# A change to a kernel

A Trainium2 kernel in Tile for eight cores. Each change is traced through the code before it is run; then its result is given, and at the end why.

## The inputs

From the reference program:

~~~python
D_MODEL = 1024
BATCH = 1
SEQ = 512
DEPTH = 1
CHUNK = 64
POOL_WINDOWS = (2, 4, 8, 16)
POOL_GROUPS = len(POOL_WINDOWS)
D_POOL = D_MODEL // 2
POOL_GC = D_POOL // POOL_GROUPS
RWKV_HEAD = 64
D_RWKV = D_MODEL
RWKV_HEADS = D_RWKV // RWKV_HEAD
D_DECAY_LORA = 64
D_AAA_LORA = 64
D_GATE_LORA = 160
D_FF = 4 * D_MODEL
N_BRANCH = 2
D_SHIFTED = 3 * D_RWKV + D_DECAY_LORA + D_AAA_LORA + D_GATE_LORA
D_IN = D_POOL + D_SHIFTED + N_BRANCH * D_MODEL
SHIFT_SPLITS = (D_RWKV, 2 * D_RWKV, 3 * D_RWKV, 3 * D_RWKV + D_DECAY_LORA,
                3 * D_RWKV + D_DECAY_LORA + D_AAA_LORA)
ALPHA = (2 * DEPTH) ** 0.25
BETA = (8 * DEPTH) ** -0.25
LN_EPS = 1e-5
GN_EPS = 64e-5
kernel_name = "hybrid_pool_rwkv7_adaln_deepnorm"
_drawn_inputs = setup_float32
def setup_float32(seed: int = 0) -> dict:
    key = jax.random.key(0)
    ks = jax.random.split(key, 28)
    L = DEPTH
    def nrm(k, shape, scale):
        return jax.random.normal(k, shape, jnp.float32) * scale
    return {
        "x": nrm(ks[0], (BATCH, SEQ, D_MODEL), 1.0),
        "c": nrm(ks[1], (BATCH, D_MODEL), 1.0),
        "w_ada": nrm(ks[2], (L, D_MODEL, 6 * D_MODEL), 0.5 * D_MODEL ** -0.5),
        "b_ada": nrm(ks[3], (L, 6 * D_MODEL), 0.02),
        "w_in": nrm(ks[4], (L, D_MODEL, D_IN), D_MODEL ** -0.5),
        "mu_shift": jax.random.uniform(ks[5], (L, D_SHIFTED), jnp.float32),
        "pool_mix": nrm(ks[6], (L, POOL_GROUPS, POOL_GC, POOL_GC), POOL_GC ** -0.5),
        "pool_scale": 1.0 + nrm(ks[7], (L, D_POOL), 0.1),
        "w_pool_up": nrm(ks[8], (L, D_POOL, D_MODEL), D_POOL ** -0.5),
        "w0": jax.random.uniform(ks[9], (L, D_RWKV), jnp.float32, -4.0, 1.0),
        "w_decay_up": nrm(ks[10], (L, D_DECAY_LORA, D_RWKV), 0.5 * D_DECAY_LORA ** -0.5),
        "a0": nrm(ks[11], (L, D_RWKV), 0.5),
        "w_aaa_up": nrm(ks[12], (L, D_AAA_LORA, D_RWKV), 0.5 * D_AAA_LORA ** -0.5),
        "w_gate_up": nrm(ks[13], (L, D_GATE_LORA, D_RWKV), D_GATE_LORA ** -0.5),
        "k_k": 0.85 + nrm(ks[14], (L, D_RWKV), 0.05),
        "k_a": 1.0 + nrm(ks[15], (L, D_RWKV), 0.05),
        "r_k": nrm(ks[16], (L, RWKV_HEADS, RWKV_HEAD), 0.1),
        "gn_g": 1.0 + nrm(ks[17], (L, D_RWKV), 0.05),
        "gn_b": nrm(ks[18], (L, D_RWKV), 0.02),
        "w_rwkv_up": nrm(ks[19], (L, D_RWKV, D_MODEL), D_RWKV ** -0.5),
        "w_out": nrm(ks[20], (L, D_MODEL, D_MODEL), BETA * D_MODEL ** -0.5),
        "ln1_g": 1.0 + nrm(ks[21], (L, D_MODEL), 0.05),
        "ln1_b": nrm(ks[22], (L, D_MODEL), 0.02),
        "w_ff1": nrm(ks[23], (L, D_MODEL, D_FF), D_MODEL ** -0.5),
        "w_ff2": nrm(ks[24], (L, D_FF, D_MODEL), BETA * D_FF ** -0.5),
        "ln2_g": 1.0 + nrm(ks[25], (L, D_MODEL), 0.05),
        "ln2_b": nrm(ks[26], (L, D_MODEL), 0.02),
    }
def setup_float32(seed=0):
    import zlib
    import numpy as np
    out = dict(_drawn_inputs(seed))
    spreads = {}
    factors = {'w_decay_up': 5.059,
     'k_k': 8.0,
     'k_a': 5.424,
     'gn_g': 7.825,
     'gn_b': 28.394,
     'ln1_b': 2.713,
     'ln2_b': 2.806,
     'pool_scale': 3.348}
    for name, (base, spread) in spreads.items():
        noise = np.random.default_rng([zlib.crc32(name.encode()), seed]).standard_normal(out[name].shape)
        drawn = base * np.exp(spread * noise) if base else spread * noise
        out[name] = __import__('jax').numpy.asarray(drawn.astype(out[name].dtype))
    for name, factor in factors.items():
        out[name] = (out[name] * factor).astype(out[name].dtype)
    return out
def setup_inputs():
    return {k: jnp.asarray(v).astype(jnp.bfloat16) for k, v in setup_float32(0).items()}
~~~

## The kernel

This version passes the check below. Parts that the changes do not touch are left out, as marked.

~~~python
import math
import numpy as np
import concourse.bass as bass
import concourse.tile as tile
from concourse import mybir
from concourse.libnrt import PhysicalAddress, logical_to_physical_core_id
from concourse.kernels.custom_comms.operand import get_peer_info
AF = mybir.ActivationFunctionType
ALU = mybir.AluOpType
BF = mybir.dt.bfloat16
F32 = mybir.dt.float32
AX = ("core_a", "core_b", "hbm")
GROUPS = [list(range(8))]
ALPHA = 2.0 ** 0.25
LN_EPS = 1e-5
GN_EPS = 64e-5
E05 = math.exp(-0.5)
NBIAS = 8
def input_shard_spec():
    return {
        "c": (None, AX),
        "w_ada": (None, AX, None),
        "w0": (None, AX), "a0": (None, AX), "k_k": (None, AX), "k_a": (None, AX),
        "r_k": (None, AX, None), "gn_g": (None, AX), "gn_b": (None, AX),
        "w_decay_up": (None, None, AX), "w_aaa_up": (None, None, AX), "w_gate_up": (None, None, AX),
        "w_ff1": (None, None, AX), "w_ff2": (None, AX, None),
    }
# ... lines 28 to 50 left out
    def __init__(self, t, q):
        self.t, self.q = t, q
    def __getitem__(self, parts):
        return self.t[parts, self.q, :]
class _Ordered:
    def __init__(self, tc, eng):
        self.tc, self.eng, self.on, self.last = tc, eng, False, None
    def __getattr__(self, name):
        f = getattr(self.eng, name)
        def call(*a, **k):
            r = f(*a, **k)
            if self.on and hasattr(r, "ins"):
                if self.last is not None:
                    self.tc.add_manual_dep(r.ins, self.last.ins.name, mybir.DependencyInfo(mybir.DependencyClass.NoSync, mybir.DependencyReason.DATA), reason="issue order")
                self.last = r
            return r
        return call
def kernel(tc, ins, outs):
# ... lines 69 to 86 left out
    SY = nc.sync
    V, S_, T_, P_ = (_Ordered(tc, e) for e in (nc.vector, nc.scalar, nc.tensor, nc.gpsimd))
    def ordered(on):
        for e in (V, S_, T_):
            e.on = on
    from contextlib import ExitStack
    with tc.sbuf_pool(name="keep", bufs=1) as keep, tc.psum_pool(name="ps", bufs=1) as pp:
# ... lines 94 to 96 left out
        def sb(shape, dt=BF, tag=None, bufs=1):
            cnt[0] += 1
            if tag:
                return cur[0].tile(shape, dt, name=f"t{cnt[0]}", tag=tag, bufs=bufs)
            return cur[0].tile(shape, dt, name=f"t{cnt[0]}")
        def kp(shape, dt=BF):
            cnt[0] += 1
            return keep.tile(shape, dt, name=f"k{cnt[0]}")
        def ps(shape, dt=F32):
            cnt[0] += 1
            return pp.tile(shape, dt, name=f"p{cnt[0]}", tag="ps", bufs=8)
        def const(val):
            t = kp([128, 1], F32)
            P_.memset(t[:], val)
            return t
        pid_s = SY.partition_id()
        pid_a = nc.scalar.partition_id()
        def after(d, *gates):
            for g in gates:
                if g is not None:
                    tc.add_manual_dep(d.ins, g.ins.name, mybir.DependencyInfo(mybir.DependencyClass.Sync, mybir.DependencyReason.DATA), reason="load order")
            return d
# ... lines 119 to 145 left out
        wkvr = sb([128, 3, 8, 128], tag="wp1")
        wk, wv, wr = (wkvr[:, i] for i in range(3))
        wda = sb([128, 128])
        NCB = 512 + 8 * 64 + 128
# ... lines 150 to 161 left out
        def loads1(gate):
            def ld(**kw):
                return after(SY.dma_start(**kw), gate)
            ld(out=wlo[:, 5:8, 0:288], in_=lo_src[:, 5:8])
            ld(out=wk, in_=dcols(512 + 1024))
        def loads1b(gate):
            def ld(**kw):
                return after(SY.dma_start(**kw), gate)
            ld(out=wda[0:64, :], in_=ins["w_decay_up"][0])
            ld(out=wda[64:128, :], in_=ins["w_aaa_up"][0])
            ld(out=cb[:, 0:128], in_=t_cb[:, 0:128])
        def loads2(gate):
            hist = [None, None, None]
            def ld(**kw):
                d = after(SY.dma_start(**kw), gate, hist[-3])
                hist.append(d)
            def small(**kw):
                after(SY.dma_start(**kw), gate)
# ... lines 180 to 182 left out
            small(out=wg[0:32, 1, :], in_=ins["w_gate_up"][0][128:160])
            ld(out=wr, in_=dcols(512))
            ld(out=wgt[:, 0], in_=dcols(3872))
            small(out=win_[:].rearrange("p a b c -> p (a b c)"), in_=t_win[bass.ds(pid_s * 80, 80), :])
# ... lines 187 to 209 left out
        def gather(dst, src, pattern, rearr=False):
            with tc.collective(replica_groups=GROUPS, shared_outs=[dst], sems=1) as cc:
                (r,) = cc.sems
                if rearr:
                    inc = cc.remote_dma_broadcast_einops(dst, src, remote_sem=r, rearrange=pattern)
                else:
                    inc = cc.remote_dma_broadcast_einops(dst, src, remote_sem=r, repeat=pattern)
                cc.wait_inc(r, inc, acquire=[dst])
        S_.preload_act_table_set("sigmoid_and_others")
# ... lines 219 to 228 left out
        def modpart(wcol, n):
            p = ps([128, 512])
            for j in range(n):
                T_.matmul(p[:, j:j + 1], lhsT=wcol(j), rhs=cond[:], start=True, stop=True)
            part = sb([128, n], F32)
            loads1(V.tensor_copy(part[:], p[:, 0:n]))
            allp = sb([128, 8, n], F32)
            gather(allp[:], part[:], "R p f -> S p R f")
            return allp
        def modsum(allp, n):
            tot = sb([128, n], F32)
            V.tensor_reduce(out=tot[:], in_=allp[:].rearrange("p r j -> p j r"), axis=mybir.AxisListType.X, op=ALU.add)
            return tot
# ... lines 242 to 244 left out
        BY_ACT = (3, 6, 7)
        BY_DVE = (0, 1, 2, 4, 5)
# ... lines 247 to 273 left out
        def own(b, act):
            if act:
                return S_.activation(hmod[:, b, :], pxo(b), AF.Identity, bias=sh1[:, b:b + 1], scale=sc1[:, b:b + 1])
            else:
                V.tensor_scalar(out=hmod[:, b, :], in0=pxo(b), scalar1=sc1[:, b:b + 1], scalar2=sh1[:, b:b + 1], op0=ALU.mult, op1=ALU.add)
# ... lines 279 to 281 left out
        loa12 = sb([128, 8, 2, 64])
        front = tc.collective(replica_groups=GROUPS, shared_outs=[hTh[0][:], hTh[1][:], loa0[:], loa12[:]], sems=4)
        cc = front.__enter__()
        incs = [cc.remote_dma_broadcast_einops(hTh[i][:].rearrange("p r k t -> p r (k t)"), hmod[:, i * 4:i * 4 + 4, :].rearrange("p k t -> p (k t)"),
                                               remote_sem=cc.sems[i], repeat="R p f -> S p R f") for i in range(2)]
        cc.wait_inc(cc.sems[0], incs[0], acquire=[hTh[0][:]])
        V.tensor_tensor(out=hh[:], in0=pxh[:], in1=bc16(sc1[:]), op=ALU.mult)
        S_.copy(hown[:, :, 16:80], hmod[:])
# ... lines 290 to 294 left out
        def xo_evac():
            S_.activation(xo[:, 0:3], pxoh[0][:, 0:3], AF.Copy, scale=ALPHA)
            S_.activation(xo[:, 4:6], pxoh[0][:, 3:5], AF.Copy, scale=ALPHA)
            S_.activation(xo[:, 3:4], pxoh[1][:, 0:1], AF.Copy, scale=ALPHA)
            S_.activation(xo[:, 6:8], pxoh[1][:, 1:3], AF.Copy, scale=ALPHA)
# ... lines 300 to 322 left out
        V.tensor_tensor(out=kk2[:], in0=col(5), in1=col(5), op=ALU.mult)
        inc = cc.remote_dma_broadcast_einops(loa0[:], lo0[:], remote_sem=cc.sems[2], repeat="R p f -> S p R f")
        cc.wait_inc(cc.sems[1], incs[1], acquire=[hTh[1][:]])
        hist, ld = loads2(g_lo)
        cc.wait_inc(cc.sems[2], inc, acquire=[loa0[:]])
        inc2 = cc.remote_dma_broadcast_einops(loa12[:].rearrange("p r m t -> p r (m t)"), lo12[:].rearrange("p a b -> p (a b)"), remote_sem=cc.sems[3], repeat="R p f -> S p R f")
        cc.wait_inc(cc.sems[3], inc2, acquire=[loa12[:]])
        front.__exit__(None, None, None)
        HF = (0, 1)
        smask = sb([128, 4, 64], F32)
        P_.memset(smask[:], 1.0)
        P_.memset(smask[:, :, 0:1], 0.0)
        def proj(w, hf, ks=range(8), p=None):
            p = ps([128, 256]) if p is None else p
            for k in ks:
                T_.matmul(p[:], lhsT=w[:, k, :], rhs=hTh[k // 4][:, hf * 4:hf * 4 + 4, k % 4, :], start=k == 0, stop=k == 7)
            return p
        flp = lambda t: t.rearrange("p a b -> p (a b)")
        fl = lambda t: t[:].rearrange("p a b -> p (a b)")
        half = lambda dt=BF, tag=None: sb([128, 4, 64], dt, tag=tag)
        hsl = lambda hf: slice(hf * 256, hf * 256 + 256)
        VEC = lambda n, dt=BF, tag=None: [[half(dt, tag and f"{tag}{i}{f}") for f in HF] for i in range(n)]
        tA, tB = sb([128, 513], F32), sb([128, 513], F32)
        for t in (tA, tB):
            P_.memset(t[:, 0:1], 0.0)
        def shift_s(p, t, i, hf):
            S_.activation(t[:, 1 + 256 * hf:257 + 256 * hf], p[:], AF.Copy, scale=col(i))
        def shift_all(p, t, i):
            S_.activation(t[:, 1:513], p[:], AF.Copy, scale=col(i))
        def shift_v(p, t, i, hf, o):
            V.scalar_tensor_tensor(out=fl(o), in0=p, scalar=omu[:, i:i + 1], in1=t[:, hsl(hf)], op0=ALU.mult, op1=ALU.add)
        ksq, kk, km, rinv, rim = VEC(5, tag="sv")
        k0, v0, r0, sa, k2, E3, kkn, at, bn, bt, kt, rt, bp, kq, dP = VEC(15)
        sgz, L = VEC(2, F32)
        E1 = [sb([128, 4, 65]) for _ in HF]
# ... lines 358 to 364 left out
        mm = sb([128, 4, 64])
        sigq = []
        def gates_gen():
            for s in range(2):
                for hf in HF:
                    p = ps([128, 256])
                    for i in range(4):
                        proj(wgt[:, s], hf, range(2 * i, 2 * i + 2), p)
                        if i < 3:
                            yield
                    def ev(p=p, s=s, hf=hf):
                        x = sb([128, 256], F32, tag="gx", bufs=4)
                        V.tensor_scalar(out=x[:], in0=p[:], scalar1=-80.0, scalar2=None, op0=ALU.max)
                        sigq.append(lambda: S_.activation(x[:], x[:], AF.Exp, scale=-1.0))
                        sigq.append(lambda: S_.activation(x[:], x[:], AF.Ln, bias=c_one[:]))
                        sigq.append(lambda: S_.activation(gsd[:, hf * 4:hf * 4 + 4, s, :], x[:].rearrange("p (a b) -> p a b", b=64), AF.Exp, scale=-1.0))
                    yield ev
        gates = gates_gen()
        def sig(n=1):
            for _ in range(n):
                if sigq:
                    sigq.pop(0)()
        def fill_gates(n=1, hold=False):
            for _ in range(n):
                ev = next(gates, None)
                if ev and not hold:
                    ev()
            return ev
        def prod(hf, n):
            if n == 1:
                V.scalar_tensor_tensor(out=fl(kkn[hf]), in0=fl(rinv[hf]), scalar=1e12, in1=fl(kk[hf]), op0=ALU.min, op1=ALU.mult)
            elif n == 2:
                V.tensor_tensor(out=fl(bn[hf]), in0=fl(kkn[hf]), in1=fl(sa[hf]), op=ALU.mult)
            elif n == 3:
                V.tensor_tensor(out=bt[hf][:], in0=bn[hf][:], in1=E3[hf][:], op=ALU.mult)
            else:
                V.tensor_tensor(out=at[hf][:], in0=kkn[hf][:], in1=E1[hf][:, :, 0:64], op=ALU.mult)
        gs = sb([128, 512])
        def gate(pg, f):
            T_.matmul(pg[:, hsl(f)], lhsT=wg[:, 0, :], rhs=loa12[:, f * 4:f * 4 + 4, 0, :], start=True, stop=False)
            T_.matmul(pg[:, hsl(f)], lhsT=wg[0:32, 1, :], rhs=loa12[0:32, f * 4:f * 4 + 4, 1, :], start=False, stop=True)
        pk = [proj(wk, hf, range(4)) for hf in HF]
        pz = [ps([128, 256]) for _ in HF]
        pa = [ps([128, 256]) for _ in HF]
# ... lines 409 to 412 left out
        for hf in HF:
            proj(wk, hf, range(4, 8), pk[hf])
        for hf in HF:
            S_.activation(fl(sgz[hf]), pz[hf][:], AF.Sigmoid, bias=col(3))
        for hf in HF:
            S_.activation(fl(sa[hf]), pa[hf][:], AF.Sigmoid, bias=col(4))
            if hf == 0:
                shift_s(pk[1], tA, 1, 1)
        S_.preload_act_table_set("natural_log_exp_and_others")
        pn = [ps([128, 256]) for _ in HF]
        V.tensor_scalar(out=tA[:, 1:257], in0=pk[0][:], scalar1=col(1), scalar2=None, op0=ALU.mult)
        for hf in HF:
            shift_v(pk[hf][:], tA, 1, hf, k0[hf])
        for hf in HF:
            V.scalar_tensor_tensor(out=fl(ksq[hf]), in0=fl(k0[hf]), scalar=kk2[:], in1=fl(k0[hf]), op0=ALU.mult, op1=ALU.mult)
        for hf in HF:
            V.tensor_tensor_scan(out=fl(L[hf]), data0=fl(smask), data1=fl(sgz[hf]), initial=0.0, op0=ALU.mult, op1=ALU.add)
        pv, pr = ps([128, 512]), ps([128, 512])
        proj(wv, 0, p=pv[:, hsl(0)])
        for hf in HF:
            T_.matmul(pn[hf][:], lhsT=ones_h, rhs=fl(ksq[hf]), start=True, stop=True)
        proj(wv, 1, p=pv[:, hsl(1)])
        for hf in HF:
            P_.tensor_scalar(out=fl(kk[hf]), in0=fl(k0[hf]), scalar1=col(5), scalar2=None, op0=ALU.mult)
# ... lines 437 to 440 left out
        for f in HF:
            gate(pg, f)
        proj(wr, 0, p=pr[:, hsl(0)])
        lnn = [sb([128, 256], F32, tag="sh", bufs=3) for _ in HF]
        def a_ln(hf):
            S_.activation(lnn[hf][:], pn[hf][:], AF.Ln, bias=c_nb[:], scale=2.0 ** 30)
        def a_rinv(hf):
            S_.activation(fl(rinv[hf]), lnn[hf][:], AF.Exp, bias=c_15[:], scale=-0.5)
        def a_e1(hf):
            return S_.activation(E1[hf][:, :, 1:65], L[hf][:], AF.Exp, scale=-E05)
        def a_e3(hf):
            S_.activation(fl(E3[hf]), fl(L[hf]), AF.Exp, scale=E05)
# ... lines 453 to 459 left out
        a_e3(1)
        shift_all(pv, tB, 2)
        for n in (1, 2, 4, 3):
            prod(0, n)
# ... lines 464 to 477 left out
            yield
            p = ps([128, 4, 64])
            for g in range(4):
                for i in range(2):
                    T_.matmul(p[:, g, :], lhsT=u[:, g * 128:(g + 1) * 128], rhs=win_[:, i, g, :], start=i == 0, stop=i == 1)
            V.tensor_copy(mm[:], p[:])
            yield
        filler = fill_gen()
        def fill(n=1):
            for _ in range(n):
                next(filler, None)
        def big(w, nm):
            for h in range(4):
                ld(out=w[:, h * 2:h * 2 + 2], in_=ins[nm][0][h * 256:(h + 1) * 256].rearrange("(k p) c -> p k c", p=128))
        big(wru, "w_rwkv_up")
        big(wout, "w_out")
        HS = (slice(0, 64), slice(64, 128))
        def hps(dt=F32):
            return ps([128, 4, 64], dt)
        def pairs(hf, terms, dt=F32, p=None):
            p = hps(dt) if p is None else p
            for c in range(4):
                for h in range(2):
                    for i, (l, r) in enumerate(terms):
                        T_.matmul(p[HS[h], c, :], lhsT=l(h, c), rhs=r(h, c), start=i == 0, stop=i == len(terms) - 1)
            return p
        tm = lambda t: (lambda h, c: t[HS[h], c, :])
        idm = lambda h, c: ident[HS[h], HS[h]]
        def evac(p, eng, rot=True):
            o = sb([128, 4, 64], tag="ev", bufs=16) if rot else half()
            if eng is S_:
                S_.copy(o[:], p[:])
            else:
                V.tensor_copy(o[:], p[:])
            return o
        def trans(hf, src):
            p = hps(BF)
            for c in range(4):
                for h in range(2):
                    T_.transpose(p[HS[h], c, :], src[HS[h], c, :], ident[HS[h], HS[h]])
            return p
        Nn, NT, Gm, P4, ID8 = VEC(5, tag="sv")
        DT, D, E1T, E2T, FT, P2, X1, X2 = VEC(8)
        for f in HF:
            P_.memset(X1[f][:], 0.0)
            P_.memset(X2[f][:], 0.0)
        def vadd(o, p, other):
            V.tensor_tensor(out=o[:], in0=p[:], in1=other, op=ALU.add)
            return o
        def vmask(o, p, m):
            V.tensor_tensor(out=o[:], in0=p[:], in1=bc4(m), op=ALU.mult)
            return o
        def pl_(o, a, b, op=ALU.mult):
            P_.tensor_tensor(out=o[:], in0=a[:], in1=b, op=op)
        pc2 = kp([128, 64], F32)
        col2 = lambda i: pc2[:, i:i + 1]
        def params():
            ptr2 = ps([128, 128], BF)
            T_.transpose(ptr2[:], prow2[:], ident[:])
            S_.copy(pc2[:], ptr2[:, 0:64])
        gg = sb([128, 512])
        bv = [half(), half()]
        bb = [half(), half()]
        rkm = sb([128, 128])
        rk = [half(), half()]
        D2, D2T, D4, D4T, W1, U0, QT, vt, akT, att, akv, btt, ktt, rbT, rkT = ([None, None] for _ in range(15))
        part2 = sb([128, 32], F32)
        allp2 = kp([128, 8, 32], F32)
        def mod_part2():
            p = ps([128, 32])
            for j in range(32):
                T_.matmul(p[:, j:j + 1], lhsT=wada2[j // 16][:, j % 16 * 128:(j % 16 + 1) * 128], rhs=cond[:], start=True, stop=True)
                if j % 8 == 7:
                    if j == 31:
                        S_.copy(part2[:], p[:])
                    yield
        mp2 = mod_part2()
        def rmask(f):
            pm_ = ps([128, 2, 4, 64])
            p = [pairs(f, [(tm(t[f]), tm(rt[f]))], p=pm_[:, i]) for i, t in enumerate((bt, kt))]
            def masks(n):
                if n:
                    rkT[f] = vmask(half(), p[1], mUPI)
                else:
                    rbT[f] = vmask(half(), p[0], mUPN)
            return masks
        def qt(f):
            QT[f] = evac(pairs(f, [(idm, tm(rt[f])), (tm(W1[f]), tm(rbT[f]))]), S_, False)
        def bonus(f):
            pb = pbo[:, hsl(f)]
            T_.matmul(pb, lhsT=rkm[:], rhs=fl(rk[f]), start=True, stop=True)
            return lambda: V.tensor_tensor(out=fl(bv[f]), in0=pb, in1=fl(v0[f]), op=ALU.mult)
        def bias(f):
            t = half(F32)
            P_.tensor_scalar(out=fl(t), in0=fl(bv[f]), scalar1=col2(9), scalar2=None, op0=ALU.add)
            P_.tensor_tensor(out=fl(bb[f]), in0=fl(t), in1=gs[:, hsl(f)], op=ALU.mult)
        P_.on = True
        wpu = [sb([128, 2, 1024], tag="wp0"), sb([128, 2, 1024], tag="wa")]
        p1 = pairs(0, [(tm(bt[0]), tm(at[0]))])
        p2 = pairs(0, [(tm(at[0]), tm(bt[0]))])
        proj(wr, 1, range(4), pr[:, hsl(1)])
        for n in (1, 2, 4, 3):
            prod(1, n)
        vmask(DT[0], p1, mDT)
        vmask(D[0], p2, mD)
        abS_ = [evac(p1, S_)]
        S_.copy(gs[:], pg[:])
        p1 = pairs(1, [(tm(bt[1]), tm(at[1]))])
        p2 = pairs(1, [(tm(at[1]), tm(bt[1]))])
        vmask(DT[1], p1, mDT)
        abS_.append(evac(p1, S_))
        vmask(D[1], p2, mD)
        PTb = [E1[f][:, :, 64:65].to_broadcast([128, 4, 64]) for f in HF]
        PTn = sb([128, 8, 1])
        for hf in HF:
            S_.activation(PTn[:, hf * 4:hf * 4 + 4, :], E1[hf][:, :, 64:65], AF.Copy, scale=-1.0)
        for f in HF:
            pl_(kt[f], k2[f], E3[f][:])
        for f in HF:
            pl_(FT[f], DT[f], bc4(mID), ALU.add)
        for f in HF:
            pl_(E1T[f], abS_[f], bc4(mE1T))
        for f in HF:
            pl_(bp[f], bt[f], PTn[:, f * 4:f * 4 + 4, :].to_broadcast([128, 4, 64]))
        for f in HF:
            pl_(E2T[f], abS_[f], bc4(mE2T))
        for f in HF:
            pl_(kq[f], kt[f], PTb[f])
        for h in range(2):
            after(P_.dma_start(out=wpu[h][:], in_=ins["w_pool_up"][0][h * 256:(h + 1) * 256].rearrange("(k p) c -> p k c", p=128)), g_e1)
        shift_v(pv[:, hsl(0)], tB, 2, 0, v0[0])
        for f in HF:
            pA = pairs(f, [(tm(DT[f]), tm(D[f]))])
            pB = pairs(f, [(tm(D[f]), tm(DT[f]))])
            D2[f] = evac(pA, V)
            D2T[f] = evac(pB, S_)
        shift_v(pv[:, hsl(1)], tB, 2, 1, v0[1])
        proj(wr, 1, range(4, 8), pr[:, hsl(1)])
        shift_all(pr, tA, 0)
        fill_gates(2)
        for f in HF:
            pA = pairs(f, [(tm(D2T[f]), tm(D2[f]))])
            pB = pairs(f, [(tm(D2[f]), tm(D2T[f]))])
            pC = pairs(f, [(idm, tm(FT[f])), (tm(D2[f]), tm(FT[f]))])
            D4[f] = evac(pA, V)
            D4T[f] = evac(pB, S_)
            S_.copy(P2[f][:], pC[:])
        shift_v(pr[:, hsl(0)], tA, 0, 0, r0[0])
        fill_gates(2)
        for f in HF:
            pA = pairs(f, [(tm(D4T[f]), tm(D4[f]))])
            pB = pairs(f, [(idm, tm(P2[f])), (tm(D4[f]), tm(P2[f]))])
            vadd(ID8[f], pA, bc4(mID))
            S_.copy(P4[f][:], pB[:])
        shift_v(pr[:, hsl(1)], tA, 0, 1, r0[1])
        params()
        fill_gates(2)
        for f in HF:
            pA = pairs(f, [(tm(P4[f]), tm(ID8[f]))])
            pB = pairs(f, [(tm(ID8[f]), tm(P4[f]))])
            V.tensor_copy(Nn[f][:], pA[:])
            S_.copy(NT[f][:], pB[:])
        sig(2)
        for f in HF:
            pl_(rt[f], r0[f], E1[f][:, :, 1:65])
        for f in HF:
            pl_(rk[f], r0[f], k2[f][:])
        P_.tensor_scalar(out=rkm[:], in0=ones_h, scalar1=col2(7), scalar2=None, op0=ALU.mult)
        def cols(t, a):
            return lambda h, c: t[HS[h], c, :].rearrange("p (q b s) -> p q b s", q=2, b=2)[:, :, a, :]
        c4 = lambda t, a: t[:].rearrange("p c (q b s) -> p (c q) b s", q=2, b=2)[:, :, a, :]
        c4p = lambda t: t[:].rearrange("p c (q s) -> p (c q) s", q=2)
        def pairs32(hf, terms):
            p = ps([128, 4, 32])
            for c in range(4):
                for h in range(2):
                    for i, (l, r) in enumerate(terms):
                        T_.matmul(p[HS[h], c, :], lhsT=l(h, c), rhs=r(h, c), start=i == 0, stop=i == len(terms) - 1)
            return p
        for f in HF:
            pA = pairs32(f, [(tm(E1T[f]), cols(Nn[f], 0))])
            V.tensor_copy(c4(X1[f], 0), c4p(pA))
        akp = [pairs(f, [(tm(kt[f]), tm(at[f]))]) for f in HF]
        fill(1)
        akT[0] = vmask(half(), akp[0], mUP)
        for f in HF:
            pA = pairs32(f, [(tm(NT[f]), cols(X1[f], 0))])
            pB = pairs32(f, [(idm, cols(NT[f], 1)), (tm(X1[f]), cols(NT[f], 1))])
            V.tensor_tensor(out=c4(Nn[f], 0), in0=c4p(pA), in1=c4(Nn[f], 0), op=ALU.add)
            S_.copy(c4(NT[f], 1), c4p(pB))
        vtp = [pairs(f, [(tm(v0[f]), lambda h, c: cen[HS[h], HS[h]])]) for f in HF]
        for f in HF:
            vt[f] = evac(vtp[f], S_, False)
        akT[1] = vmask(half(), akp[1], mUP)
        fill_gates(2)
        fill(2)
        sig(2)
        for f in HF:
            pA = pairs32(f, [(tm(E2T[f]), lambda h, c, f=f: Nn[f][HS[h], c, 0:32])])
            V.tensor_copy(X2[f][:, :, 0:32], pA[:])
        pat = [trans(f, at[f]) for f in HF]
        fill(1)
        for f in HF:
            pA = pairs32(f, [(tm(X2[f]), lambda h, c, f=f: NT[f][HS[h], c, 32:64])])
            V.tensor_tensor(out=NT[f][:, :, 32:64], in0=pA[:], in1=NT[f][:, :, 32:64], op=ALU.add)
        for f in HF:
            att[f] = evac(pat[f], V, False)
        for f in HF:
            akv[f] = evac(pairs(f, [(tm(akT[f]), tm(vt[f]))]), S_, False)
        for f in HF:
            P_.tensor_tensor(out=dP[f][:], in0=bc4(mID), in1=PTb[f], op=ALU.mult)
        for f in HF:
            btt[f] = evac(trans(f, bp[f]), S_, False)
        fill_gates(4)
        fill(1)
        MT = NT
        for f in HF:
            pA = pairs(f, [(tm(MT[f]), tm(att[f]))])
            pB = pairs(f, [(tm(MT[f]), tm(akv[f]))])
            W1[f] = evac(pA, V, False)
            U0[f] = evac(pB, S_, False)
        for f in HF:
            ktt[f] = evac(trans(f, kq[f]), S_, False)
        V.tensor_scalar(out=gg[:], in0=gs[:], scalar1=col2(8), scalar2=None, op0=ALU.mult)
        of = kp([128, 8, 64])
        oa = kp([128, 8, 64])
        Sst = sb([128, 8, 64])
        Hs = []
        def gh(f):
            pA = pairs(f, [(tm(W1[f]), tm(btt[f]))])
            vadd(Gm[f], pA, dP[f][:])
            p = pairs(f, [(tm(btt[f]), tm(U0[f])), (tm(ktt[f]), tm(vt[f]))])
            Hs.append(half(F32))
            if f == 0:
                S_.copy(Sst[:, 1, :], p[:, 0, :])
            S_.copy(Hs[f][:], p[:])
        def gn_gen(lo, hi):
            n, f = (hi - lo), lo // 4
            q = slice(lo % 4, lo % 4 + n)
            pq_ = po_[lo // 2 - f][:]
            osq, rst, y1, y2 = (sb([128, n, 64])[:] for i in range(4))
            gsl = gg[:].rearrange("p (c t) -> p c t", t=64)[:, lo:hi, :]
            S_.square(osq, pq_)
            V.tensor_tensor(out=y1, in0=pq_, in1=gsl, op=ALU.mult)
            yield
            pvar = hps()[:, 0:n, :]
            T_.matmul(flp(pvar), lhsT=j64, rhs=flp(osq), start=True, stop=True)
            yield
            lnv = sb([128, 256], F32, tag="sh", bufs=3)[:, 0:n * 64]
            S_.activation(lnv, flp(pvar), AF.Ln, bias=c_gneps[:])
            yield
            S_.activation(flp(rst), lnv, AF.Exp, scale=-0.5)
            yield
            V.tensor_tensor(out=y2, in0=y1, in1=rst, op=ALU.mult)
            yield
            V.tensor_tensor(out=of[:, lo:hi, :], in0=y2, in1=bb[f][:, q, :], op=ALU.add)
            yield
        nx = lambda g: next(g, None)
        def step(c):
            e = c - 1
            if e:
                V.tensor_tensor(out=Sst[:, c, :], in0=pch[e % 2][:, e // 2, :], in1=Hs[e // 4][:, e % 4, :], op=ALU.add)
            if c < 7:
                for h in range(2):
                    T_.matmul(pch[c % 2][HS[h], c // 2, :], lhsT=Gm[c // 4][HS[h], c % 4, :], rhs=Sst[HS[h], c, :], start=True, stop=True)
        po = lambda c: _Row(po_[0], c) if c < 4 else _Row(po_[c // 2 - 1], c % 2)
        def out1(c):
            f, q = c // 4, c % 4
            for h in range(2):
                o = po(c)[HS[h]]
                T_.matmul(o, lhsT=U0[f][HS[h], q, :], rhs=rbT[f][HS[h], q, :], start=True, stop=False)
                T_.matmul(o, lhsT=vt[f][HS[h], q, :], rhs=rkT[f][HS[h], q, :], start=False, stop=c == 0)
        def out2(c):
            f, q = c // 4, c % 4
            for h in range(2):
                T_.matmul(po(c)[HS[h]], lhsT=Sst[HS[h], c, :], rhs=QT[f][HS[h], q, :], start=False, stop=True)
        gh(0)
        mid = tc.collective(replica_groups=GROUPS, shared_outs=[allp2[:], gal[:], oa[:]], sems=3)
        mc = mid.__enter__()
        pch = [ps([128, 4, 64]) for _ in range(2)]
        pbo = ps([128, 512])
        bo = [bonus(f) for f in HF]
        step(1)
        for f in HF:
            bo[f]()
            bias(f)
        gh(1)
        rm0 = rmask(0)
        po_ = [hps(), ps([128, 2, 64]), ps([128, 2, 64])]
        gn = [gn_gen(0, 4), gn_gen(4, 6), gn_gen(6, 8)]
        def warm(n, rhs):
            pw = ps([128, 512])
            for _ in range(n):
                T_.matmul(pw[:], lhsT=ident[:], rhs=rhs, start=True, stop=True)
        def pool_up():
            pyp = ps([128, 8, 64])
            for b in range(8):
                for g in range(4):
                    T_.matmul(pyp[:, b, :], lhsT=wpu[g // 2][:, g % 2, b * 128:(b + 1) * 128], rhs=mp[:, g, :], start=g == 0, stop=g == 3)
                yield pyp
        step(2)
        rm0(0)
        fill_gates(2)
        sig(2)
        step(3)
        gev = fill_gates(2, True)
        sig(2)
        step(4)
        gev()
        rm1 = rmask(1)
        step(5)
        sig(12)
        ginc = mc.remote_dma_broadcast_einops(gal[:], gsd[:].rearrange("p a s t -> p a (s t)"), remote_sem=mc.sems[0], rearrange="R p S f -> S p R f")
        qt(0)
        rm1(0)
        fill(1)
        step(6)
        rm0(1)
        qt(1)
        fill(2)
        out1(0)
        out1(1)
        out2(1)
        rm1(1)
        step(7)
        for c in (2, 3):
            out1(c)
            out2(c)
        nx(gn[0])
        fill(1)
        for c in (4, 5):
            out1(c)
            out2(c)
        nx(gn[1])
        for c in (6, 7):
            out1(c)
            out2(c)
        nx(gn[2])
        for g in (0, 1):
            nx(gn[g])
        fill(1)
        nx(gn[2])
        nx(gn[0])
        nx(gn[1])
        nx(gn[0])
        nx(gn[2])
        nx(gn[1])
        nx(gn[2])
        warm(1, wru[:, 0, 0:512])
        for _ in range(2):
            nx(mp2)
        pmx = hps()
        for g in range(4):
            T_.matmul(pmx[:, g, :], lhsT=pmix[:, g, :], rhs=mm[:, g, :], start=True, stop=True)
        nx(gn[0])
        mp = sb([128, 4, 64])
        V.tensor_tensor(out=mp[:], in0=pmx[:], in1=pc2[:, 13:17].unsqueeze(2).to_broadcast([128, 4, 64]), op=ALU.mult)
        nx(gn[0])
        for g in (1, 2, 1, 2):
            nx(gn[g])
        for _ in range(2):
            nx(mp2)
        warm(1, wru[:, 0, 0:512])
        pup = pool_up()
        for _ in range(8):
            pyp = next(pup)
        warm(2, wru[:, 0, 0:512])
        pinc = mc.remote_dma_broadcast_einops(allp2[:], part2[:], remote_sem=mc.sems[2], repeat="R p f -> S p R f")
        oinc = mc.remote_dma_broadcast_einops(oa[:], of[:], remote_sem=mc.sems[1], rearrange="R p S f -> S p R f")
        g_of = V.last
        for h in range(2):
            after(SY.dma_start(out=wf1[:, h * 4:h * 4 + 4], in_=ins["w_ff1"][0][h * 512:(h + 1) * 512].rearrange("(k p) c -> p k c", p=128)), g_of)
        mc.wait_inc(mc.sems[0], ginc, acquire=[gal[:]])
        mc.wait_inc(mc.sems[1], oinc, acquire=[oa[:]])
        mc.wait_inc(mc.sems[2], pinc, acquire=[allp2[:]])
        mid.__exit__(None, None, None)
        xo_evac()
        yp = kp([128, 8, 64])
        V.tensor_tensor(out=yp[:], in0=pyp[:], in1=sg[:, :, 0, :], op=ALU.mult)
        def scale1(lo, hi):
            for k in range(lo, hi):
                V.tensor_scalar(out=wf1[:, k, :], in0=wf1[:, k, :], scalar1=A2[:, k:k + 1], scalar2=None, op0=ALU.mult)
        stack.close()
        stack = ExitStack()
        cur[0] = stack.enter_context(tc.sbuf_pool(name="phase_b", bufs=1, reuse_waits="tile"))
        hl = lambda: [sb([128, 4, 64]) for _ in HF]
        b4 = lambda i: slice(i * 4, i * 4 + 4)
        parts = [(0, 4), (4, 6), (6, 8)]
        pyr = [ps([128, b - a, 64]) for a, b in parts]
        mi = [None] * 8
        for i, (lo, hi) in enumerate(parts):
            for b in range(lo, hi):
                for r in range(8):
                    T_.matmul(pyr[i][:, b - lo, :], lhsT=wru[:, r, b * 128:(b + 1) * 128], rhs=oa[:, r, :], start=r == 0, stop=r == 7)
            yr, m_ = sb([128, hi - lo, 64]), sb([128, hi - lo, 64])
            g_yr = V.tensor_tensor(out=yr[:], in0=pyr[i][:], in1=sg[:, lo:hi, 1, :], op=ALU.mult)
            V.tensor_tensor(out=m_[:], in0=yr[:], in1=yp[:, lo:hi, :], op=ALU.add)
            for b in range(lo, hi):
                mi[b] = m_[:, b - lo, :]
        for h in range(2):
            after(SY.dma_start(out=wf2[:, h * 2:h * 2 + 2], in_=ins["w_ff2"][0][h * 256:(h + 1) * 256].rearrange("(k p) c -> p k c", p=128)), g_yr)
        for i_, nm in ((0, "ln2_g"), (1, "ln2_b")):
            for h in range(2):
                after(SY.dma_start(out=g2b[h * 64:h * 64 + 64, i_, :], in_=ins[nm][:, h * 512:h * 512 + 512].to_broadcast([64, 512])), g_yr)
        gt1_ = sb([128, 8], F32)
        V.tensor_reduce(out=gt1_[:], in_=allp2[:, :, 0:8].rearrange("p r j -> p j r"), axis=mybir.AxisListType.X, op=ALU.add)
        gt1 = sb([128, 8], F32)
        V.scalar_tensor_tensor(out=gt1[:], in0=gt1_[:], scalar=1.0, in1=pcb[:, 16:24], op0=ALU.add, op1=ALU.add)
        mb2 = kp([128, 24], F32)
        t4, t2 = sb([128, 4, 24], F32), sb([128, 2, 24], F32)
        P_.tensor_tensor(out=t4[:], in0=allp2[:, 0:4, 8:32], in1=allp2[:, 4:8, 8:32], op=ALU.add)
        P_.tensor_tensor(out=t2[:], in0=t4[:, 0:2], in1=t4[:, 2:4], op=ALU.add)
        P_.tensor_tensor(out=mb2[:], in0=t2[:, 0], in1=t2[:, 1], op=ALU.add)
        P_.tensor_tensor(out=mb2[:], in0=mb2[:], in1=pcb[:, 24:48], op=ALU.add)
        P_.tensor_scalar(out=mb2[:, 8:24], in0=mb2[:, 8:24], scalar1=1.0, scalar2=None, op0=ALU.add)
        sh2, sc2, gt2 = (mb2[:, i * 8:i * 8 + 8] for i in range(3))
        A2 = kp([128, 8], F32)
        P_.tensor_tensor(out=A2[:], in0=pc2[:, 17:25], in1=sc2, op=ALU.mult)
        B2 = kp([128, 8], F32)
        P_.tensor_tensor(out=B2[:], in0=pc2[:, 25:33], in1=sc2, op=ALU.mult)
        B2b = kp([128, 8])
        P_.tensor_tensor(out=B2b[:], in0=B2[:], in1=sh2, op=ALU.add)
        ag1 = kp([128, 16], F32)
        P_.tensor_scalar(out=ag1[:], in0=pc2[:, 17:33], scalar1=ALPHA, scalar2=None, op0=ALU.mult)
        pmo = [ps([128, 2, 64]) for _ in range(4)]
        xb, sq, xc = hl(), hl(), hl()
        bcs = lambda a: a.unsqueeze(1).to_broadcast([128, 4, 64])
        bcf = lambda a: a.unsqueeze(2).to_broadcast([128, 4, 64])
        pm, pq = ps([128, 64]), ps([128, 64])
        def mix(b, rs_):
            for r in rs_:
                T_.matmul(pmo[b // 2][:, b % 2, :], lhsT=wout[:, r, b * 128:(b + 1) * 128], rhs=mi[r], start=r == 0, stop=r == 7)
        for rs_ in (range(4), range(4, 6)):
            for b in range(0, 8, 2):
                mix(b, rs_)
        for b in range(0, 8, 2):
            mix(b, (6, 7))
            mix(b + 1, range(8))
        for q in range(4):
            i, h2 = q // 2, slice(q % 2 * 2, q % 2 * 2 + 2)
            for b in (q * 2, q * 2 + 1):
                V.scalar_tensor_tensor(out=xb[i][:, b % 4, :], in0=pmo[q][:, b % 2, :], scalar=gt1[:, b:b + 1], in1=xo[:, b, :], op0=ALU.mult, op1=ALU.add)
            if q == 3:
                V.tensor_tensor(out=sq[i][:, h2, :], in0=xb[i][:, h2, :], in1=xb[i][:, h2, :], op=ALU.mult)
            else:
                S_.square(sq[i][:, h2, :], xb[i][:, h2, :])
            for b in (q * 2, q * 2 + 1):
                T_.matmul(pm[:], lhsT=onesm, rhs=xb[i][:, b % 4, :], start=b == 0, stop=b == 7)
            for b in (q * 2, q * 2 + 1):
                T_.matmul(pq[:], lhsT=onesm, rhs=sq[i][:, b % 4, :], start=b == 0, stop=b == 7)
        pb1 = ps([128, 4])
        for m in range(4):
            for k in range(8):
                T_.matmul(pb1[:, m:m + 1], lhsT=wf1[:, k, m * 128:(m + 1) * 128], rhs=B2b[:, k:k + 1], start=k == 0, stop=k == 7)
        mu = sb([128, 64])
        V.tensor_copy(mu[:], pm[:])
        m2 = sb([128, 64], F32)
        S_.square(m2[:], pm[:])
        var = sb([128, 64], F32)
        V.tensor_tensor(out=var[:], in0=pq[:], in1=m2[:], op=ALU.subtract)
        for i in HF:
            V.tensor_tensor(out=xc[i][:], in0=xb[i][:], in1=bcs(mu[:]), op=ALU.subtract)
        rs = sb([128, 64])
        lv = sb([128, 64], F32)
        S_.activation(lv[:], var[:], AF.Ln, bias=c_lneps[:])
        S_.activation(rs[:], lv[:], AF.Exp, scale=-0.5)
        xn = hl()
        xp = [(0, 1), (1, 4), (4, 8)]
        for a, b in xp:
# ... lines 947 to 949 left out
        pieces = [(0, 4), (1, 5), (2, 6), (3,), (7,)]
        fs = [sb([128, 8, len(q), 64]) for q in pieces]
        fr = [sb([128, 8, len(q), 64]) for q in pieces]
        yt = [sb([128, 256]) for _ in HF]
        ya = [sb([128, 8, 256]) for _ in HF]
        tail = tc.collective(replica_groups=GROUPS, shared_outs=[a[:] for a in xa + fr + ya], sems=12)
        tcc = tail.__enter__()
        r3 = lambda t: t[:].rearrange("p a b c -> p a (b c)")
        xinc = [tcc.remote_dma_broadcast_einops(r3(xa[j]), xn[a // 4][:, a % 4:a % 4 + b - a, :].rearrange("p k t -> p (k t)"),
                                                remote_sem=tcc.sems[j], repeat="R p f -> S p R f") for j, (a, b) in enumerate(xp)]
        for j in range(3):
            tcc.wait_inc(tcc.sems[j], xinc[j], acquire=[xa[j][:]])
        warm(7, wru[:, 0, 0:512])
        scale1(0, 8)
# ... lines 964 to 986 left out
        def ff2(p, b, ms, t=slice(0, 512)):
            for m in ms:
                T_.matmul(p[:], lhsT=wf2[:, m, b * 128:(b + 1) * 128], rhs=hf1[:, m, t], start=m == 0, stop=m == 3)
        for j, q in enumerate(pieces):
            if q == (7,):
                pp2 = [ps([128, 256]) for _ in HF]
                for i in HF:
                    ff2(pp2[i], 7, range(4), hsl(i))
                S_.copy(fs[j][:, 0:4, 0, :], pp2[0][:].rearrange("p (a t) -> p a t", t=64))
                V.tensor_copy(fs[j][:, 4:8, 0, :], pp2[1][:].rearrange("p (a t) -> p a t", t=64))
            else:
# ... lines 998 to 1001 left out
                for i, b in enumerate(q):
                    ff2(pp2[i], b, (3,) if j == 0 else range(4))
                    (S_.copy if i == 0 else V.tensor_copy)(fs[j][:, :, i, :], pp2[i][:].rearrange("p (a t) -> p a t", t=64))
            finc.append(tcc.remote_dma_broadcast_einops(r3(fr[j]), r3(fs[j]), remote_sem=tcc.sems[3 + j], rearrange="R p S f -> S p R f"))
        for j, q in enumerate(pieces):
            tcc.wait_inc(tcc.sems[3 + j], finc[j], acquire=[fr[j][:]])
        pt0, pt1 = ps([128, 384]), ps([128, 128])
        bst = sb([128, 2, 6], F32)
# ... lines 1010 to 1042 left out
        for arm in tc.SwitchCoreId([mybir.EngineType.Pool, mybir.EngineType.SP, mybir.EngineType.Activation], n=128):
# ... lines 1044 to 1046 left out
            for n, (q, h) in enumerate(yp_):
                tcc.remote_dma(ya[q][HS[h], rank, :], yt[q][HS[h]], remote_sem=tcc.sems[8 + n], pid=peer.peer_pid, routing_id=peer.peer_routing_id, dma_engine_mask=peer.peer_dma_mask)
            if rank == 0:
                for n, (q, h) in enumerate(yp_):
                    tcc.wait_inc(tcc.sems[8 + n], sum(get_peer_info(c, chip[0]).peer_dma_mask.bit_count() for c in chip), acquire=[ya[q][HS[h]]])
                    (SY, nc.scalar)[h].dma_start(out=ov[h][:, :, q * 256:q * 256 + 256], in_=ya[q][HS[h]])
        tail.__exit__(None, None, None)
        stack.close()
~~~

## The check

Each version is built for the chip and then run in the instruction-level simulator with its race detector on. The run must end, and the outputs must be finite and agree with the reference within bounds. A version can fail by a data race, a semaphore race, a deadlock, NaN or inf, wrong values, a read of memory that it has not written, or a refusal by the build. The simulator fills memory that was never written with NaN and refuses most reads of bytes that still belong to an earlier tile. Tile gives a tile its slot at its first write; tiles of one tag take their slots in the order in which the code first writes them, while other ready work may be reordered; a deadlock over slots is found when the kernel is built.

## Change 1, to the kernel above

~~~diff
--- before.py
+++ after.py
@@ -575,7 +575,6 @@
         wpu = [sb([128, 2, 1024], tag="wp0"), sb([128, 2, 1024], tag="wa")]
         p1 = pairs(0, [(tm(bt[0]), tm(at[0]))])
         p2 = pairs(0, [(tm(at[0]), tm(bt[0]))])
-        proj(wr, 1, range(4), pr[:, hsl(1)])
         for n in (1, 2, 4, 3):
             prod(1, n)
         vmask(DT[0], p1, mDT)
@@ -584,6 +583,7 @@
         S_.copy(gs[:], pg[:])
         p1 = pairs(1, [(tm(bt[1]), tm(at[1]))])
         p2 = pairs(1, [(tm(at[1]), tm(bt[1]))])
+        proj(wr, 1, range(4), pr[:, hsl(1)])
         vmask(DT[1], p1, mDT)
         abS_.append(evac(p1, S_))
         vmask(D[1], p2, mD)
@@ -605,16 +605,14 @@
             pl_(kq[f], kt[f], PTb[f])
         for h in range(2):
             after(P_.dma_start(out=wpu[h][:], in_=ins["w_pool_up"][0][h * 256:(h + 1) * 256].rearrange("(k p) c -> p k c", p=128)), g_e1)
-        shift_v(pv[:, hsl(0)], tB, 2, 0, v0[0])
         for f in HF:
             pA = pairs(f, [(tm(DT[f]), tm(D[f]))])
             pB = pairs(f, [(tm(D[f]), tm(DT[f]))])
             D2[f] = evac(pA, V)
             D2T[f] = evac(pB, S_)
-        shift_v(pv[:, hsl(1)], tB, 2, 1, v0[1])
+        shift_v(pv[:, hsl(0)], tB, 2, 0, v0[0])
         proj(wr, 1, range(4, 8), pr[:, hsl(1)])
         shift_all(pr, tA, 0)
-        fill_gates(2)
         for f in HF:
             pA = pairs(f, [(tm(D2T[f]), tm(D2[f]))])
             pB = pairs(f, [(tm(D2[f]), tm(D2T[f]))])
@@ -622,14 +620,14 @@
             D4[f] = evac(pA, V)
             D4T[f] = evac(pB, S_)
             S_.copy(P2[f][:], pC[:])
-        shift_v(pr[:, hsl(0)], tA, 0, 0, r0[0])
+        shift_v(pv[:, hsl(1)], tB, 2, 1, v0[1])
         fill_gates(2)
         for f in HF:
             pA = pairs(f, [(tm(D4T[f]), tm(D4[f]))])
             pB = pairs(f, [(idm, tm(P2[f])), (tm(D4[f]), tm(P2[f]))])
             vadd(ID8[f], pA, bc4(mID))
             S_.copy(P4[f][:], pB[:])
-        shift_v(pr[:, hsl(1)], tA, 0, 1, r0[1])
+        shift_v(pr[:, hsl(0)], tA, 0, 0, r0[0])
         params()
         fill_gates(2)
         for f in HF:
@@ -654,10 +652,12 @@
                     for i, (l, r) in enumerate(terms):
                         T_.matmul(p[HS[h], c, :], lhsT=l(h, c), rhs=r(h, c), start=i == 0, stop=i == len(terms) - 1)
             return p
+        akp = [pairs(f, [(tm(kt[f]), tm(at[f]))]) for f in HF]
         for f in HF:
             pA = pairs32(f, [(tm(E1T[f]), cols(Nn[f], 0))])
             V.tensor_copy(c4(X1[f], 0), c4p(pA))
-        akp = [pairs(f, [(tm(kt[f]), tm(at[f]))]) for f in HF]
+        shift_v(pr[:, hsl(1)], tA, 0, 1, r0[1])
+        fill_gates(2)
         fill(1)
         akT[0] = vmask(half(), akp[0], mUP)
         for f in HF:
@@ -786,9 +786,10 @@
         gev()
         rm1 = rmask(1)
         step(5)
+        sig(len(sigq) - 1)
+        qt(0)
         sig(12)
         ginc = mc.remote_dma_broadcast_einops(gal[:], gsd[:].rearrange("p a s t -> p a (s t)"), remote_sem=mc.sems[0], rearrange="R p S f -> S p R f")
-        qt(0)
         rm1(0)
         fill(1)
         step(6)
@@ -804,18 +805,17 @@
             out1(c)
             out2(c)
         nx(gn[0])
-        fill(1)
         for c in (4, 5):
             out1(c)
             out2(c)
-        nx(gn[1])
         for c in (6, 7):
             out1(c)
             out2(c)
+        fill(1)
+        nx(gn[1])
         nx(gn[2])
         for g in (0, 1):
             nx(gn[g])
-        fill(1)
         nx(gn[2])
         nx(gn[0])
         nx(gn[1])
@@ -823,6 +823,8 @@
         nx(gn[2])
         nx(gn[1])
         nx(gn[2])
+        fill(1)
+        nx(gn[0])
         warm(1, wru[:, 0, 0:512])
         for _ in range(2):
             nx(mp2)
@@ -832,7 +834,6 @@
         nx(gn[0])
         mp = sb([128, 4, 64])
         V.tensor_tensor(out=mp[:], in0=pmx[:], in1=pc2[:, 13:17].unsqueeze(2).to_broadcast([128, 4, 64]), op=ALU.mult)
-        nx(gn[0])
         for g in (1, 2, 1, 2):
             nx(gn[g])
         for _ in range(2):
@@ -842,8 +843,8 @@
         for _ in range(8):
             pyp = next(pup)
         warm(2, wru[:, 0, 0:512])
+        oinc = mc.remote_dma_broadcast_einops(oa[:], of[:], remote_sem=mc.sems[1], rearrange="R p S f -> S p R f")
         pinc = mc.remote_dma_broadcast_einops(allp2[:], part2[:], remote_sem=mc.sems[2], repeat="R p f -> S p R f")
-        oinc = mc.remote_dma_broadcast_einops(oa[:], of[:], remote_sem=mc.sems[1], rearrange="R p S f -> S p R f")
         g_of = V.last
         for h in range(2):
             after(SY.dma_start(out=wf1[:, h * 4:h * 4 + 4], in_=ins["w_ff1"][0][h * 512:(h + 1) * 512].rearrange("(k p) c -> p k c", p=128)), g_of)
~~~

### Trace

1. The hunks in order.
 - Hunk 1: `proj(wr, 1, range(4), ...)` (tensor queue, bank of `pr`, columns 256 to 511) moves behind the second `p1`/`p2` pairs.
 - Hunk 2: the `v0[0]` shift moves behind the `D2` loop, and one `fill_gates(2)` goes.
 - Hunk 3: the `v0[1]` shift moves behind the `D4` loop, and the `r0[0]` shift moves behind the `ID8`/`P4` loop.
 - Hunk 4: `akp` moves ahead of the `X1` loop; the `r0[1]` shift and a `fill_gates(2)` are placed behind that loop.
 - Hunk 5: `sig(len(sigq) - 1)` and `qt(0)` go ahead of `sig(12)`.
 - Hunk 6: `fill(1)` and `nx(gn[...])` calls are reordered.
 - Hunk 7: the `oinc` and `pinc` broadcasts swap; semaphores 1 and 2, destinations `oa` and `allp2`.

2. Hunk 1: does `pr` or a PSUM slot suffer? `pr` already owns its bank, so no tile is added. Half 1 still begins with `start=True` at k=0 and ends at k=7 in `range(4, 8)`. By the Trainium skill's PSUM page, a first matmul clears bits over the bank's written quadrants; half 0 finished its accumulation beforehand and its data stay. `shift_all(pr, tA, 0)` follows k=7. Closed.

3. Do the gates keep their count? `gates_gen` yields 4 times in each of 4 groups, 16 in all. The new calls give 2, 2, 2, 2, 4, 2, 2 = 16, so `gev = fill_gates(2, True)` still receives the sixteenth yield, an `ev`. Each group queues 3 entries, 12 in all. The four `sig(2)` calls take 8, four remain after `gev()`, `sig(3)` runs, and `sig(12)` takes the last. `gsd` is complete before `ginc`.

4. PSUM slots in the `D4` loop: does holding `pv` longer exceed 8? Live tiles are `pv`, `pr`, `pA`, `pB`, `pC`, which is 5, and no gate tile is open since the removed `fill_gates(2)` was the one that opened it. Even two tiles behind `pxoh`, whose allocation is left out, would make 7. `akp` adds two tiles ahead of each single `pA`; with `pr` that is 4. No excess shows.

5. Values of `v0`: who reads them first? The first printed read is `vtp`, `tm(v0[f])`, which comes after both shifts. `tB` is not refilled in the printed lines between them. That part holds.

6. Values of `r0`: who reads them first? The Pool lines `for f in HF: pl_(rt[f], r0[f], E1[f][:, :, 1:65])` and `for f in HF: pl_(rk[f], r0[f], k2[f][:])` stand behind `sig(2)`, ahead of `def cols`. The diff does not move them.
 - f=0: `shift_v(pr[:, hsl(0)], tA, 0, 0, r0[0])` stands before `params()`, so it precedes them.
 - f=1: `shift_v(pr[:, hsl(1)], tA, 0, 1, r0[1])` used to stand before `params()`. It now stands after the `X1` loop, behind `akp`, which is behind the two Pool loops.

7. Could another line fill `r0[1]` earlier? It is one of the untagged tiles of `VEC(15)`, made by `half()`, 128 x 4 x 64 bf16, without a memset in the printed lines. Its data come from columns 256 to 511 of `pr`, which are complete only after `proj(wr, 1, range(4, 8), ...)`; between there and the Pool loops no line is left out. So the first access to `r0[1]` in the code is a read. Dependencies are recorded in code order: the later Vector write becomes a write after that read, not a producer for it. `rt[1]` and `rk[1]` are therefore computed from bytes that nobody has written, or from a tile without a slot.

8. The remaining places. `qt(0)` needs `rbT[0]`, written by `rm0(0)` before `step(3)`, and `W1[0]`; both precede it. Each `gn` generator needs 6 calls: `gn[0]` gets 1+1+1+1+1+1, and `gn[1]` and `gn[2]` also get 6. `fill` keeps its number of calls, and the last stands before `pmx` reads `mm`; its body is partly left out. The swapped broadcasts keep separate semaphores, and `of` and `part2` are complete before both.

9. Weighing: the counts, slots and swapped sends show no fault. The `r0[1]` read ahead of its only write is fixed by code order, so it occurs on every schedule, and Pool meets it before any output exists. NaN would be its consequence, but the read of unwritten memory should be reported first. A build-time complaint about the missing slot is a smaller possibility. The forecast is a failure by a read of memory never written.

Verdict before the run: it reads memory that it has not written, or goes out of bounds (chance of passing: 3 in 100).

### Result

The version read memory that it had not written, or went out of bounds.

~~~text
concourse.bass_interp.WorkerFailure: Worker process crashed during simulation: 1 (exit code 1), 2 (exit code 1), 3 (exit code 1), 4 (exit code 1), 5 (exit code 1), 6 (exit code 1), 7 (exit code 1), 8 (exit code 1)
Worker 1 raised RuntimeError: Attempt to read data for sbuf tensor t85_357 (id: 78) accessed memory that's uninitialized
(The other workers' errors are in this exception's `raised`, and on stderr.)
~~~

## Trying a fix

Steps 6 and 7 found it: `t85_357` (id 78), reported uninitialized by worker 1, is likely `r0[1]`; its allocation number rests on left-out lines. The Pool reads must follow the moved shift; moving them keeps the change's shift placement.

~~~diff
--- before.py
+++ after.py
@@ -637,8 +637,4 @@
             S_.copy(NT[f][:], pB[:])
         sig(2)
-        for f in HF:
-            pl_(rt[f], r0[f], E1[f][:, :, 1:65])
-        for f in HF:
-            pl_(rk[f], r0[f], k2[f][:])
         P_.tensor_scalar(out=rkm[:], in0=ones_h, scalar1=col2(7), scalar2=None, op0=ALU.mult)
         def cols(t, a):
@@ -658,4 +654,8 @@
             V.tensor_copy(c4(X1[f], 0), c4p(pA))
         shift_v(pr[:, hsl(1)], tA, 0, 1, r0[1])
+        for f in HF:
+            pl_(rt[f], r0[f], E1[f][:, :, 1:65])
+        for f in HF:
+            pl_(rk[f], r0[f], k2[f][:])
         fill_gates(2)
         fill(1)
~~~

Both halves of `r0` are now written before Pool reads them, and every printed reader of `rt` and `rk`, in `rmask`, `qt` and `bonus`, comes later. The patch adds no tile and leaves PSUM, gate and send counts alone. Pool now issues `rkm` before the moved products, which do not depend on it. The remaining risk is a left-out reader inside `fill_gen`, or a later fault that the early stop hid; both look small. Chance of passing: 88 in 100.

The patched version passed the check.

The run confirms that the fault is gone and that the change's hunks pass together; it tests no hunk alone, and the patched version was not run on a chip. The patch moves only the Pool reads of `r0`, `E1` and `k2`. `r0[0]` was already written ahead of them, and `E1` and `k2` are read by earlier Pool lines, so the tile that the message reported was `r0[1]`. The shift stays where the change put it. Only the f=1 products needed to move; `rt[0]` and `rk[0]` could have stayed behind `sig(2)`.

## Why change 1 failed

The rule comes from the language: Tile takes dependencies from the order of the code, so a write traced after a read is ordered behind it and cannot supply it. Before the change both `r0` shifts stood ahead of `params()`, and so ahead of the Pool reads.

A chip would be harmed too (not run): `rt[1]` and `rk[1]` would be computed from stale bytes, and they feed `rbT[1]`, `rkT[1]`, `QT[1]` and the bonus term.

The trace in hindsight. Steps 6 and 7 decided it, and they hold.

Recounted: 16 gate yields, 12 queued entries and six calls for each of the three `gn` generators all agree with the code.

Step 4's slot count allowed for `pxoh`, whose allocation is left out, and so rested partly on a guess; step 8 left the body of `fill_gen` open. The patched version keeps the change's order of PSUM tiles, the `gn` order and the swapped sends unchanged, so those doubts close for the check.

To carry over. When a change moves a write of a tile later past other blocks, list every reader that needs that write, on all engines, Pool included, and check that each still follows it in code order.
